# A change to a kernel

A Trainium2 kernel in raw Bass. Each change is traced through the code before it is run; then its result is given, and at the end why.

## The inputs

From the reference program:

~~~python
D_MODEL = 1024
BATCH = 1
SEQ = 512
DEPTH = 1
CONV_WIDTH = 1024
CONV_K = 3
MLSTM_HEADS = 8
MLSTM_DQK = 128
MLSTM_DV = 128
MLSTM_CHUNK = 64
MLSTM_QK_W = MLSTM_HEADS * MLSTM_DQK
MLSTM_V_W = MLSTM_HEADS * MLSTM_DV
RMS_EPS = 1e-6
N_BRANCHES = 2
N_EXPERTS = 64
N_GROUPS = 8
TOPK_GROUPS = 4
GROUP_SCORE_TOPK = 2
TOP_K = 8
D_EXPERT = 256
D_SHARED = 256
ROUTED_SCALE = 2.5
PLE_DIM = 256
ALPHA = (2 * DEPTH) ** 0.25
BETA = (8 * DEPTH) ** -0.25
LN_EPS = 1e-5
IN_WIDTH = 3 * CONV_WIDTH + 2 * MLSTM_QK_W + 2 * MLSTM_V_W + 2 * MLSTM_HEADS + N_BRANCHES * D_MODEL
kernel_name = 'hybrid_conv_mlstm_moe_deepnorm'
_drawn_inputs = setup_inputs
def setup_inputs(seed: int = 0) -> dict:
    key = jax.random.key(seed)
    ks = jax.random.split(key, 32)
    def nrm(k, shape, scale):
        return jax.random.normal(k, shape, jnp.float32) * scale
    H = MLSTM_HEADS
    return {
        'x': nrm(ks[0], (BATCH, SEQ, D_MODEL), 1.0),
        'p': nrm(ks[1], (DEPTH, BATCH, SEQ, PLE_DIM), 1.0),
        'w_in': nrm(ks[2], (DEPTH, D_MODEL, IN_WIDTH), D_MODEL ** -0.5),
        'conv_w': nrm(ks[3], (DEPTH, CONV_K, CONV_WIDTH), CONV_K ** -0.5),
        'b_igate': nrm(ks[4], (DEPTH, H), 0.1),
        'b_fgate': jnp.linspace(3.0, 6.0, H, dtype=jnp.float32)[None, :] + nrm(ks[5], (DEPTH, H), 0.1),
        'mlstm_norm_g': 1.0 + nrm(ks[6], (DEPTH, MLSTM_V_W), 0.02),
        'w_branch_a': nrm(ks[7], (DEPTH, CONV_WIDTH, D_MODEL), BETA * CONV_WIDTH ** -0.5),
        'w_branch_b': nrm(ks[8], (DEPTH, MLSTM_V_W, D_MODEL), BETA * MLSTM_V_W ** -0.5),
        'w_out': nrm(ks[9], (DEPTH, D_MODEL, D_MODEL), BETA * D_MODEL ** -0.5),
        'ln1_g': 1.0 + nrm(ks[10], (DEPTH, D_MODEL), 0.02),
        'ln1_b': nrm(ks[11], (DEPTH, D_MODEL), 0.02),
        'w_router': nrm(ks[12], (DEPTH, D_MODEL, N_EXPERTS), D_MODEL ** -0.5),
        'router_bias': nrm(ks[13], (DEPTH, N_EXPERTS), 0.01),
        'w_exp_gate': nrm(ks[14], (DEPTH, N_EXPERTS, D_MODEL, D_EXPERT), D_MODEL ** -0.5),
        'w_exp_up': nrm(ks[15], (DEPTH, N_EXPERTS, D_MODEL, D_EXPERT), D_MODEL ** -0.5),
        'w_exp_down': nrm(ks[16], (DEPTH, N_EXPERTS, D_EXPERT, D_MODEL), BETA * D_EXPERT ** -0.5),
        'w_sh_gate': nrm(ks[17], (DEPTH, D_MODEL, D_SHARED), D_MODEL ** -0.5),
        'w_sh_up': nrm(ks[18], (DEPTH, D_MODEL, D_SHARED), D_MODEL ** -0.5),
        'w_sh_down': nrm(ks[19], (DEPTH, D_SHARED, D_MODEL), BETA * D_SHARED ** -0.5),
        'w_ple_gate': nrm(ks[20], (DEPTH, D_MODEL, D_MODEL), D_MODEL ** -0.5),
        'w_ple_proj': nrm(ks[21], (DEPTH, PLE_DIM, D_MODEL), BETA * PLE_DIM ** -0.5),
        'ln2_g': 1.0 + nrm(ks[22], (DEPTH, D_MODEL), 0.02),
        'ln2_b': nrm(ks[23], (DEPTH, D_MODEL), 0.02),
    }
def setup_inputs(seed=0):
    import zlib
    import numpy as np
    out = dict(_drawn_inputs(seed))
    spreads = {}
    factors = {'b_igate': 64.0, 'mlstm_norm_g': 4.488, 'ln2_g': 7.997, 'ln2_b': 8.225}
    for name, (base, spread) in spreads.items():
        noise = np.random.default_rng([zlib.crc32(name.encode()), seed]).standard_normal(out[name].shape)
        drawn = base * np.exp(spread * noise) if base else spread * noise
        out[name] = __import__('jax').numpy.asarray(drawn.astype(out[name].dtype))
    for name, factor in factors.items():
        out[name] = (out[name] * factor).astype(out[name].dtype)
    return out
~~~

## The kernel

This version passes the check below. Parts that the changes do not touch are left out, as marked.

~~~python
from contextlib import ExitStack
import concourse.bass as bass
from concourse import mybir
F32 = mybir.dt.float32
F32R = mybir.dt.float32r
I32 = mybir.dt.int32
BF16 = mybir.dt.bfloat16
ALU = mybir.AluOpType
ACT = mybir.ActivationFunctionType
AX_X = mybir.AxisListType.X
P = 128
KB = 1024
class Chain:
    def __init__(self, eng, sem):
        self.eng, self.sem, self.base, self.step = eng, sem, 0, 0
    def link(self, ins):
        ins.then_inc(self.sem, 1)
        self.step += 1
        self.eng.wait_ge(self.sem, self.base + self.step)
# ... lines 20 to 35 left out
def hybrid_layer(nc, x, p, w_in, conv_w, b_igate, b_fgate, norm_g, w_a, w_b, w_out, ln1_g, ln1_b,
                 w_router, router_bias, w_eg, w_eu, w_ed, w_sg, w_su, w_sd, w_pg, w_pp, ln2_g, ln2_b, out):
    _, SEQ, D = x.shape
# ... lines 39 to 41 left out
    E = w_eg.shape[1]
    F = w_eg.shape[3]
    NT = SEQ // P
    KD = D // P
    KF = F // P
    ALPHA = 2.0 ** 0.25
    TOP_K, TOP_GROUPS, ROUTED_SCALE = 8, 4, 2.5
    OOB = 4096
# ... lines 50 to 68 left out
    with ExitStack() as ctx:
        def sem(name):
            return ctx.enter_context(nc.semaphore(name))
# ... lines 72 to 74 left out
        split_hi = at("split_hi", 0, [P, 3, 2048], F32R)
        split_lo = at("split_lo", 24, [P, 3, 2048], F32R)
        raw = at("raw", 48, [P, 6, 2048])
# ... lines 78 to 84 left out
        R = 96
# ... lines 86 to 100 left out
        C = R + 108
        ident = at("ident", C, [P, P])
# ... lines 103 to 127 left out
        T = R + 48
# ... lines 129 to 133 left out
        before = at("before", T + 5, [P, 8, 8])
# ... lines 135 to 151 left out
        route_cols = at("route_cols", R + 96, [P, NT, E + 2, 4], F32R)
        slot_of = at("slot_of", R + 100.25, [P, NT, E + 2])
        one_hot = at("one_hot", R + 101.3125, [P, NT, P], F32R)
        ex_h = at("ex_h", R + 104, [P, F])
        exT_hi = at("exT_hi", R + 105, [P, KF, P], F32R)
        exT_lo = at("exT_lo", R + 106, [P, KF, P], F32R)
        split_hi_b = at("split_hi_b", R + 32, [P, 3, 2048], F32R)
        split_lo_b = at("split_lo_b", R + 56, [P, 3, 2048], F32R)
        xg = [at(f"xg{b}", R + 4 * b, [P, D]) for b in range(2)]
        xgT_hi = at("xgT_hi", R + 8, [P, KD, P], F32R)
        xgT_lo = at("xgT_lo", R + 12, [P, KD, P], F32R)
        y_out = [at(f"y_out{b}", R + 80 + 4 * b, [P, D]) for b in range(2)]
        iota_row = at("iota_row", C + 2.25, [P, P])
# ... lines 165 to 168 left out
        tok_idx = [at(f"tok_idx{b}", o + 0.0625 * (1 + b), [P, 1], I32) for b in range(2)]
        dst_idx = [at(f"dst_idx{b}", o + 0.0625 * (3 + b), [P, 1], I32) for b in range(2)]
        ln_s = at("ln_s", C + 3.5625, [P, 8, NT])
        counts = at("counts", C + 3.6875, [P, 2])
        counts_i = at("counts_i", C + 3.71875, [P, 1], I32)
# ... lines 174 to 176 left out
        gate_all = at("gate_all", R + 103.59375, [P, E + 2])
# ... lines 178 to 180 left out
        parts = [at(f"parts{j}", 32 * j, [P, 8, D]) for j in range(3)]
        tail_s = [at(f"tail_s{j}", R + 32 + 4 * j, [P, D]) for j in range(4)]
        x1_dram = nc.dram_tensor("x1_rows", (SEQ, D), F32, kind="Internal").ap()
        y_dram = nc.dram_tensor("expert_rows", (TOP_K * SEQ, D), F32, kind="Internal").ap()
        bank = [ctx.enter_context(nc.psum_tensor(f"bank{i}", [P, 512], F32)) for i in range(8)]
# ... lines 186 to 226 left out
        ya_hi_done = sem("ya_hi_done")
        ya_lo_done = sem("ya_lo_done")
        a_done = sem("a_done")
        g_done = sem("g_done")
        mixa_done = sem("mixa_done")
        yb_done = sem("yb_done")
        ybh_done = sem("ybh_done")
        ybl_done = sem("ybl_done")
        og_done = sem("og_done")
        mix_done = sem("mix_done")
# ... lines 237 to 242 stand in the diff
        lists_written = sem("lists_written")
        ln_loaded = sem("ln_loaded")
        x1_loaded = sem("x1_loaded")
        rb_loaded = sem("rb_loaded")
        ln2_loaded = sem("ln2_loaded")
        x1_stored = sem("x1_stored")
        out_stored = sem("out_stored")
        resid_done = sem("resid_done")
        bn_done = sem("bn_done")
        seed_in = sem("seed_in")
# ... lines 253 to 274 left out
        tables_done = sem("tables_done")
# ... lines 276 to 283 left out
        xgT_ready = sem("xgT_ready")
        xgTh_done = sem("xgTh_done")
        xgTl_done = sem("xgTl_done")
        gu_ready = sem("gu_ready")
        silu_done = sem("silu_done")
        h_done = sem("h_done")
        exT_ready = sem("exT_ready")
        exTh_done = sem("exTh_done")
        exTl_done = sem("exTl_done")
        y_ready = sem("y_ready")
        y_done = sem("y_done")
# ... lines 295 to 309 stand in the diff
            sp.dma_start(x_in[:], x_tok).then_inc(x_loaded, 16)
            sp.dma_start(wg_raw[:], win_r[:, :, GATES:GATES + 2 * HEADS]).then_inc(small_loaded, 16)
            sp.dma_start(param_rows[0:24, :], conv_w[0].rearrange("j (m c) -> (j m) c", c=P)).then_inc(small_loaded, 16)
            sp.dma_start(param_rows[24:32, :], norm_g[0].rearrange("(m c) -> m c", c=P)).then_inc(small_loaded, 16)
            sp.dma_start(bias_if[:, 0:1], b_igate[0].rearrange("(h a) -> h a", a=1)).then_inc(small_loaded, 16)
            sp.dma_start(bias_if[:, 1:2], b_fgate[0].rearrange("(h a) -> h a", a=1)).then_inc(small_loaded, 16)
            def load(turn, s, src, cols=None, slots=3):
                n = turn.piece(s)
                slot = s % 3
                if not isinstance(n, int):
                    sp.wait_ge(lo_done, n - 2)
                    sp.sem_inc(loads_issued, 1)
                elif n >= 3:
                    sp.wait_ge(lo_done, n - 2)
                dst = raw[:, slot, 0:src.shape[1] * src.shape[2]].rearrange("p (k n) -> p k n", k=src.shape[1])
                sp.dma_start(dst, src).then_inc(raw_full[slot], 16)
            def cols_of(w, first, i):
                return w[:, :, bass.ds(first + COLS * i, COLS)]
            def load_a(i):
                t = Turn(0, 6, i)
                for s, name in enumerate(["q", "k", "v", "c_in", "c_val", "c_out"]):
                    load(t, s, cols_of(win_r, COL[name], i))
            load_a(0)
            sp.dma_start(p_in[:], p_tok).then_inc(p_loaded, 16)
            with sp.Fori(1, 4) as i:
                load_a(i)
            with sp.Fori(0, 4) as i:
# ... lines 337 to 340 left out
            with sp.Fori(0, 4) as i:
                t = Turn(36, 3, i)
                load(t, 0, cols_of(wpp_r, 0, i))
                load(t, 1, cols_of(win_r, MERGE + D, i))
                load(t, 2, cols_of(wb_t, 0, i))
            b, use = Turn(45, 3, 0).tile(3)
            sp.wait_ge(acc_full[b], use + 1)
            sp.dma_start(x1[:], x_tok).then_inc(x1_loaded, 16)
            sp.dma_start(r_bias[:], router_bias[0:1, :].broadcast_to([P, E])).then_inc(rb_loaded, 16)
            def load_at(n, src, slot):
                if n >= 3:
                    sp.wait_ge(lo_done, n - 2)
                dst = raw[:, slot, 0:src.shape[1] * src.shape[2]].rearrange("p (k n) -> p k n", k=src.shape[1])
                sp.dma_start(dst, src).then_inc(raw_full[slot], 16)
            for n in range(4):
                load_at(48 + n, wo_t[:, :, COLS * n:COLS * (n + 1)], n % 3)
                if n == 2:
                    sp.wait_ge(mixl_done, KD)
                    sp.dma_start(ln_g[:], ln1_g[0:1, :].broadcast_to([P, D])).then_inc(ln_loaded, 16)
                    sp.dma_start(ln_b[:], ln1_b[0:1, :].broadcast_to([P, D])).then_inc(ln_loaded, 16)
# ... lines 361 to 363 left out
            for tt in range(NT):
                sp.wait_ge(x1_done, tt + 1)
                sp.dma_start(x1_dram[P * tt:P * (tt + 1), :], x1[:, tt, :]).then_inc(x1_stored, 16)
# ... lines 367 to 369 left out
            def load_expert(i, b, first=False):
                e = 2 * i + b
                for s, w in enumerate((w_eg, w_eu, w_ed)):
                    n = 60 + 3 * e + s
                    back = 2 if first and b == 0 else 5
                    sp.wait_ge(lo_done, n - back)
                    if not isinstance(i, int):
                        sp.sem_inc(loads_issued, 1)
                    src = w[0].rearrange("e (p k) n -> p e (k n)", p=P)[:, bass.ds(e, 1), :]
                    sp.dma_start(raw[:, 3 * b + s:3 * b + s + 1, :], src).then_inc(raw_full[3 * b + s], 16)
            for b in range(2):
                load_expert(0, b, first=True)
            with sp.Fori(1, E // 2) as i:
                for b in range(2):
                    load_expert(i, b)
            sp.wait_ge(y_ready, E)
# ... lines 386 to 391 stand in the diff
                    sp.wait_ge(part_done, 1)
                sp.dma_start(parts[tt % 3][:], rows[tt]).then_inc(part_loaded[tt], 16)
            out_tok = out[0].rearrange("(t p) d -> p t d", p=P)
            for tt in range(NT):
                sp.wait_ge(out_done, tt + 1)
                sp.dma_start(out_tok[:, tt, :], y_acc[:, tt, :]).then_inc(out_stored, 16)
            sp.wait_ge(out_stored, 16 * NT)
        @block.gpsimd
        def _(pool):
            ch = Chain(pool, pool_chain)
            nc.gpsimd.memset(one_col[:], 1.0).then_inc(consts_made, 1)
            ch.link(nc.gpsimd.memset(ones_f[:], 1.0))
            ch.link(nc.gpsimd.memset(ident[:], 0.0))
            nc.gpsimd.affine_select(out=ident[:], in_=ident[:], compare_op=ALU.not_equal, fill=1.0, base=0,
# ... lines 406 to 409 left out
            with pool.Fori(0, 4) as i:
                for hl in range(2):
                    for a in range(NT):
# ... lines 413 to 415 left out
                        nc.gpsimd.tensor_tensor(blk, blk, causal[:], ALU.mult).then_inc(mask_done, 1)
# ... lines 417 to 419 left out
            nc.gpsimd.iota(iota_t[:, 0, :], pattern=[[P, NT]], base=-OOB, channel_multiplier=1).then_inc(iota_done, 1)
            nc.gpsimd.iota(iota_t[:, 1, :], pattern=[[TOP_K * P, NT]], base=-OOB, channel_multiplier=TOP_K).then_inc(iota_done, 1)
            for tt in range(NT):
                pool.wait_ge(x1_norm, tt + 1)
                nc.gpsimd.tensor_tensor(x1[:, tt, :], x1[:, tt, :], ln_b[:], ALU.add).then_inc(x1_done, 1)
# ... lines 425 to 427 left out
            for b in range(2):
                nc.gpsimd.memset(xg[b][:], 0.0).then_inc(xg_clear, 1)
            gathered, scattered = (gathered0, gathered1), (scattered0, scattered1)
            def gather(b):
                nc.gpsimd.indirect_dma_start(out=xg[b][:], out_offset=None, in_=x1_dram,
                                             in_offset=bass.IndirectOffsetOnAxis(ap=tok_idx[b][:, 0:1], axis=0),
                                             bounds_check=SEQ - 1, oob_is_err=False).then_inc(gathered[b], 16)
            def scatter(b):
                nc.gpsimd.indirect_dma_start(out=y_dram, in_=y_out[b][:], in_offset=None,
                                             out_offset=bass.IndirectOffsetOnAxis(ap=dst_idx[b][:, 0:1], axis=0),
                                             bounds_check=TOP_K * SEQ - 1, oob_is_err=False).then_inc(scattered[b], 16)
            pool.wait_ge(xg_clear, 2)
            pool.sem_inc(y_free, 2)
# ... lines 441 to 443 left out
            def expert_io(i, b, last=False):
                e = 2 * i + b
                if not last:
                    pool.wait_ge(idx_done, e + 3)
                    pool.wait_ge(xgT_ready, e + 1)
                    pool.sem_inc(pool_tick, 1)
                    gather(b)
                pool.wait_ge(dst_done, e + 1)
                pool.wait_ge(y_done, 2 * e + 3)
                pool.sem_inc(pool_tick, 1)
                scatter(b)
                pool.wait_ge(scattered[b], 16 * (i + 1))
                pool.sem_inc(y_free, 1)
            with pool.Fori(0, E // 2 - 1) as i:
                for b in range(2):
# ... lines 459 to 464 stand in the diff
                slot = s % 3
                n = turn.piece(s)
                act.wait_ge(raw_full[slot], 16 * (turn.third(s) + 1))
                if not (isinstance(n, int) and n < 3):
                    b, use = turn.tile(2 * (s - 3) + 1)
                    act.wait_ge(acc_full[b], use + 1)
                nc.scalar.activation(split_hi[:, slot, :], raw[:, slot, :], ACT.Copy).then_inc(hi_done, 1)
            act.sem_inc(tr_done, 1)
            act.sem_inc(y_done, 1)
            for kk in range(KD):
                act.wait_ge(xT_ready, kk + 1)
                nc.scalar.activation(xT_hi[:, kk, :], bank[kk][:], ACT.Copy).then_inc(xT_hi_done, 1)
                if kk == 0:
                    act.wait_ge(small_loaded, 16 * 5)
                    nc.scalar.activation(wg_hi[:], wg_raw[:], ACT.Copy).then_inc(wg_split, 1)
            for s in range(3):
                hi(Turn(0, 3, 0), s)
            for kk in range(KF):
                act.wait_ge(xT_ready, KD + kk + 1)
                nc.scalar.activation(pT_hi[:, kk, :], bank[kk][:], ACT.Copy).then_inc(xT_hi_done, 1)
# ... lines 485 to 491 left out
            with act.Fori(0, 4) as i:
                t = Turn(0, 6, i)
                def evac(tile, out_, free=True, **kw):
                    b, use = t.tile(tile)
                    act.wait_ge(acc_full[b], use + 1)
                    return nc.scalar.activation(out_, bank[b][:], ACT.Copy, **kw)
# ... lines 498 to 518 left out
                def head_back(hl):
                    act.wait_ge(tr_ready, 2 * i + hl + 1)
                    nc.scalar.activation(hT[:, bass.ds(2 * i + hl, 1), :],
                                         MB[:].rearrange("p (a n) -> p a n", a=1), ACT.Copy).then_inc(tr_done, 1)
# ... lines 523 to 536 left out
                nc.scalar.activation(yaT_hi[:, bass.ds(2 * i, 1), :], conv_c[:, 0:1, :], ACT.Copy).then_inc(ya_hi_done, 1)
# ... lines 538 to 540 left out
                nc.scalar.activation(yaT_hi[:, bass.ds(2 * i + 1, 1), :], conv_c[:, 1:2, :], ACT.Copy).then_inc(ya_hi_done, 1)
                head_back(1)
                hi(t, 8)
            with act.Fori(0, 4) as i:
                t = Turn(24, 3, i)
                for m in range(2):
# ... lines 547 to 549 left out
                    nc.scalar.activation(branch[:, m, :], bank[b][:], ACT.Copy).then_inc(acc_free[b], 1)
# ... lines 551 to 562 left out
                for m in range(2):
                    act.wait_ge(yb_done, 2 * i + m + 1)
                    nc.scalar.activation(ybT_hi[:, bass.ds(2 * i + m, 1), :], yb_tmp[:, m:m + 1, :], ACT.Copy).then_inc(ybh_done, 1)
            act.wait_ge(mixa_done, 2 + KD)
            with act.Fori(0, 4) as i:
                t = Turn(36, 3, i)
                for m in range(2):
                    b, use = t.tile(m)
                    act.wait_ge(acc_full[b], use + 1)
                    nc.scalar.activation(ple_proj[:, 2 * m:2 * m + 2, bass.ds(COLS * i, COLS)],
                                         bank[b][:].rearrange("p (t n) -> p t n", t=2), ACT.Copy).then_inc(acc_free[b], 1)
# ... lines 574 to 579 left out
                for m in range(2):
                    act.wait_ge(mix_done, 2 * i + m + 1)
                    nc.scalar.activation(mix_hi[:, bass.ds(2 * i + m, 1), :], branch[:, m:m + 1, :], ACT.Copy).then_inc(mixh_done, 1)
                hi(t, 5)
            def hi_at(n, free=None, width=2048):
# ... lines 585 to 587 left out
                nc.scalar.activation(split_hi[:, n % 3, 0:width], raw[:, n % 3, 0:width], ACT.Copy).then_inc(hi_done, 1)
# ... lines 589 to 598 left out
            for tt in range(NT):
                act.wait_ge(x1_done, tt + 1)
                nc.scalar.activation(y_acc[:, tt, :], x1[:, tt, :], ACT.Copy, scale=ALPHA).then_inc(y_init, 1)
            for kk in range(KD):
                act.wait_ge(x1T_ready, kk + 1)
                nc.scalar.activation(x1T_hi[:, kk, :], bank[3 + kk % 5][:], ACT.Copy).then_inc(x1T_hi_done, 1)
            hi_at(55, (router_ready, 1))
            nc.scalar.activation(scores_s[:].rearrange("p t e -> p (t e)"), bank[0][:, 0:NT * E], ACT.Sigmoid).then_inc(scores_done, 1)
            for tt in range(NT):
# ... lines 608 to 610 left out
                nc.scalar.activation(sh_s[:], bank[3 + tt][:, 0:F], ACT.Silu).then_inc(sh_silu, 1)
            for kk in range(KF):
                act.wait_ge(shT_ready, kk + 1)
                nc.scalar.activation(shT_hi[:, kk, :], bank[7 if kk == 0 else 2][:], ACT.Copy).then_inc(shT_hi_done, 1)
# ... lines 615 to 626 left out
            sets_hi = (split_hi, split_hi_b)
            def expert_hi(i, b, s):
# ... lines 629 to 631 left out
                nc.scalar.activation(sets_hi[o][:, s, :], raw[:, slot, :], ACT.Copy).then_inc(hi_done, 1)
            def gathered_hi(count, half):
                act.wait_ge(xgT_ready, count)
                nc.scalar.activation(xgT_hi[:, 4 * half:4 * half + 4, :].rearrange("p k n -> p (k n)"), bank[2 + half][:],
                                     ACT.Copy).then_inc(xgTh_done, 1)
            for half in range(2):
                gathered_hi(1, half)
            act.wait_ge(ple_done, 16)
            def expert_act(i, b, last=False):
# ... lines 641 to 645 left out
                nc.scalar.activation(ex_h[:], bank[0][:, 0:F], ACT.Silu).then_inc(silu_done, 1)
                if not last:
                    for half in range(2):
                        gathered_hi(e + 2, half)
                act.wait_ge(exT_ready, e + 1)
                nc.scalar.activation(exT_hi[:].rearrange("p k n -> p (k n)"), bank[4][:, 0:KF * P], ACT.Copy).then_inc(exTh_done, 1)
                if not last:
                    expert_hi(i, b, 2)
                act.wait_ge(y_ready, e + 1)
                act.wait_ge(y_free, e + 1)
                for half in range(2):
                    nc.scalar.activation(y_out[b][:, 512 * half:512 * (half + 1)], bank[6 + half][:], ACT.Copy).then_inc(y_done, 1)
            with act.Fori(0, E // 2 - 1) as i:
                for b in range(2):
# ... lines 660 to 665 stand in the diff
            ch = Chain(dve, dve_chain)
            def lo(turn, s):
                slot = s % 3
                dve.wait_ge(hi_done, turn.piece(s) + 1)
                nc.vector.tensor_tensor(split_lo[:, slot, :], raw[:, slot, :], split_hi[:, slot, :].bitcast(F32),
                                        ALU.subtract).then_inc(lo_done, 1)
            for s_, n_ in ((ya_lo_done, 1), (mixa_done, 2), (ybl_done, 2)):
                dve.sem_inc(s_, n_)
            dve.memset(conv_u[:, :, 0:2], 0.0).then_inc(consts_made, 1)
            dve.memset(v_ext[:, :, :, DH:DH + 2], 1.0).then_inc(consts_made, 1)
            for kk in range(KD):
                dve.wait_ge(xT_hi_done, kk + 1)
                nc.vector.tensor_tensor(xT_lo[:, kk, :], bank[kk][:], xT_hi[:, kk, :].bitcast(F32), ALU.subtract).then_inc(xT_lo_done, 1)
            dve.wait_ge(wg_split, 1)
            nc.vector.tensor_tensor(wg_lo[:], wg_raw[:], wg_hi[:].bitcast(F32), ALU.subtract).then_inc(wg_split, 1)
# ... lines 681 to 687 left out
            ch.link(nc.vector.tensor_scalar(i_pre[:], bank[3][0:HEADS, :], bias_if[:, 0:1], None, ALU.add))
            ch.link(nc.vector.tensor_scalar(f_pre[:], bank[4][0:HEADS, :], bias_if[:, 1:2], None, ALU.add))
            nc.vector.scalar_tensor_tensor(nabs[:], f_pre[:], -1.0, f_pre[:], ALU.mult, ALU.max).then_inc(gate_step, 1)
            dve.wait_ge(gate_fn, 2)
            ch.link(nc.vector.scalar_tensor_tensor(logf[:], f_pre[:], 0.0, nabs[:], ALU.min, ALU.subtract))
            ch.link(nc.vector.tensor_tensor_scan(tmp[:], logf[:], logf[:], 0.0, ALU.add, ALU.bypass))
            ch.link(nc.vector.tensor_tensor(i_pre[:], i_pre[:], tmp[:], ALU.subtract))
            ch.link(nc.vector.tensor_tensor_scan(run_max[:], i_pre[:], i_pre[:], 0.0, ALU.max, ALU.bypass))
            nc.vector.tensor_tensor(run_sum[:], tmp[:], run_max[:], ALU.add).then_inc(gate_step, 1)
# ... lines 697 to 700 left out
            for kk in range(KF):
                dve.wait_ge(xT_hi_done, KD + kk + 1)
                nc.vector.tensor_tensor(pT_lo[:, kk, :], bank[kk][:], pT_hi[:, kk, :].bitcast(F32), ALU.subtract).then_inc(xT_lo_done, 1)
            with dve.Fori(0, 4) as i:
                ch.enter_loop(i, 30)
                t = Turn(0, 6, i)
                h_of = lambda hl: bass.ds(2 * i + hl, 1)
# ... lines 708 to 711 left out
                def select_max(hl):
                    nc.vector.tensor_scalar(max_sel[:, hl, :], run_max[:], ident[0:HEADS, h_of(hl)], None, ALU.mult).then_inc(sel_done, 1)
                def exponents(hl):
                    dve.wait_ge(mb_ready, 2 * i + hl + 1)
                    for a in range(NT):
                        nc.vector.tensor_scalar(decay[:, hl, SEG[a]:SEG[a] + SEQ - P * a], MB[:, P * a:SEQ],
                                                g_tok[:, a, h_of(hl)], 0.0, ALU.subtract, ALU.max).then_inc(arg_done, 1)
                def scores(hl):
                    dve.wait_ge(s_ready, 2 * i + hl + 1)
                    dve.wait_ge(mask_done, 8 * i + 4 * hl + 4)
                    for a in range(NT):
                        b, c0 = S_PLACE[a]
                        seg = decay[:, hl, SEG[a]:SEG[a] + SEQ - P * a]
                        nc.vector.tensor_tensor(seg, b[:, c0:c0 + SEQ - P * a], seg, ALU.mult).then_inc(pt_done, 1)
                def normalise(hl):
# ... lines 727 to 734 left out
                    nc.vector.tensor_scalar(hs[:, 4, :], hs[:, 3, :], RMS_EPS, None, ALU.add).then_inc(ln_in, 1)
# ... lines 736 to 741 left out
                    for j in range(NT):
                        b, c0 = NUM_PLACE[j]
                        nc.vector.tensor_scalar(head_out[:, j, :], b[:, c0:c0 + DH], hs[:, 8, j:j + 1], None, ALU.mult).then_inc(head_done, 1)
                lo(t, 3)
                lo(t, 4)
                for m in range(2):
                    src, free = acc(4 + m)
                    nc.vector.tensor_copy(v_ext[:, 2 * m:2 * m + 2, :, 0:DH], src.rearrange("p (t h d) -> p t h d", t=2, h=2)).then_inc(free, 1)
# ... lines 750 to 755 left out
                def gate_in(m):
                    src, free = acc(8 + m)
                    b, use = t.tile(6 + m)
                    dve.wait_ge(acc_free[b], use + 2)
                    nc.vector.tensor_tensor(conv_u[:, m, 2:SEQ + 2], src, conv_c[:, m, :], ALU.mult).then_inc(free, 1)
# ... lines 761 to 773 left out
                def gate_out(m):
                    src, free = acc(10 + m)
                    nc.vector.tensor_tensor(conv_c[:, m, :], src, conv_c[:, m, :], ALU.mult).then_inc(free, 1)
                def ya_lo(m):
                    dve.wait_ge(ya_hi_done, 2 * i + m + 1)
                    nc.vector.tensor_tensor(yaT_lo[:, bass.ds(2 * i + m, 1), :], conv_c[:, m:m + 1, :],
                                            yaT_hi[:, bass.ds(2 * i + m, 1), :].bitcast(F32), ALU.subtract).then_inc(ya_lo_done, 1)
# ... lines 781 to 794 left out
            with dve.Fori(0, 4) as i:
# ... lines 796 to 798 left out
                for m in range(2):
                    ready(t, 2 + m)
                    nc.vector.tensor_tensor(mixed_a[:, c(m), :], branch[:, m:m + 1, :], merge_g[:, m:m + 1, :], ALU.mult).then_inc(mixa_done, 1)
                lo(t, 4)
                for m in range(2):
                    ready(t, 4 + m)
                    nc.vector.scalar_tensor_tensor(yb_tmp[:, m:m + 1, :], hT[:, c(m), :], params[:, bass.ds(2 * i + m + 24, 1)],
                                                   yb_tmp[:, m:m + 1, :], ALU.mult, ALU.mult).then_inc(yb_done, 1)
                lo(t, 5)
                for m in range(2):
                    dve.wait_ge(ybh_done, 2 * i + m + 1)
                    nc.vector.tensor_tensor(ybT_lo[:, c(m), :], yb_tmp[:, m:m + 1, :], ybT_hi[:, c(m), :].bitcast(F32), ALU.subtract).then_inc(ybl_done, 1)
            with dve.Fori(0, 4) as i:
# ... lines 812 to 815 left out
                for m in range(2):
# ... lines 817 to 819 left out
                    nc.vector.tensor_tensor(branch[:, m, :], bank[b][:], merge_g[:, m, :], ALU.mult).then_inc(acc_free[b], 1)
                    dve.wait_ge(acc_free[b], use + 2)
                    nc.vector.tensor_tensor(branch[:, m:m + 1, :], branch[:, m:m + 1, :], mixed_a[:, c(m), :], ALU.add).then_inc(mix_done, 1)
                for m in range(2):
                    dve.wait_ge(mixh_done, 2 * i + m + 1)
                    nc.vector.tensor_tensor(mix_lo[:, c(m), :], branch[:, m:m + 1, :], mix_hi[:, c(m), :].bitcast(F32), ALU.subtract).then_inc(mixl_done, 1)
                lo(t, 5)
            def lo_at(n, width=2048):
                dve.wait_ge(hi_done, n + 1)
                nc.vector.tensor_tensor(split_lo[:, n % 3, 0:width], raw[:, n % 3, 0:width],
                                        split_hi[:, n % 3, 0:width].bitcast(F32), ALU.subtract).then_inc(lo_done, 1)
# ... lines 831 to 834 left out
            def rstd(k):
                nc.vector.tensor_scalar(ln_s[:, 0, :], bn_mv[:, :, 1], LN_EPS, None, ALU.add).then_inc(seed_in, 1)
# ... lines 837 to 844 left out
            for s in range(4):
                for m in range(2):
# ... lines 847 to 849 left out
                    nc.vector.scalar_tensor_tensor(blk, blk, ALPHA, bank[b][:].rearrange("p (t n) -> p t n", t=2),
                                                   ALU.mult, ALU.add).then_inc(acc_free[b], 1)
# ... lines 852 to 857 left out
            for tt in range(NT):
                ch.link(nc.vector.tensor_scalar(x1[:, tt, :], x1[:, tt, :], bn_mv[:, tt, 0:1], ln_s[:, 4, tt:tt + 1], ALU.subtract, ALU.mult))
                nc.vector.tensor_tensor(x1[:, tt, :], x1[:, tt, :], ln_g[:], ALU.mult).then_inc(x1_norm, 1)
# ... lines 861 to 868 left out
            for kk in range(KD):
                dve.wait_ge(x1T_hi_done, kk + 1)
                nc.vector.tensor_tensor(x1T_lo[:, kk, :], bank[3 + kk % 5][:], x1T_hi[:, kk, :].bitcast(F32), ALU.subtract).then_inc(x1T_lo_done, 1)
# ... lines 872 to 909 left out
            def tables():
# ... lines 911 to 915 left out
                nc.vector.tensor_copy(counts_i[:], counts[:, 0:1]).then_inc(tables_done, 1)
            for tt in range(NT):
                dve.wait_ge(sh_silu, tt + 1)
                nc.vector.tensor_tensor(sh_h[tt][:], bank[3 + tt][:, F:2 * F], sh_s[:], ALU.mult).then_inc(sh_done, 1)
            tables()
            for kk in range(KF):
                dve.wait_ge(shT_hi_done, kk + 1)
                nc.vector.tensor_tensor(shT_lo[:, kk, :], bank[7 if kk == 0 else 2][:], shT_hi[:, kk, :].bitcast(F32), ALU.subtract).then_inc(shT_lo_done, 1)
            dve.wait_ge(y_init, NT)
            for half in range(2):
                for tt in range(NT):
                    k = NT * half + tt
                    dve.wait_ge(shd_ready, k + 1)
                    blk = y_acc[:, tt, 512 * half:512 * (half + 1)]
                    nc.vector.tensor_tensor(blk, bank[3 + tt][:], blk, ALU.add).then_inc(shd_done, 1)
# ... lines 931 to 934 left out
            def one_hot_of(e):
                where = slot_of[:, :, bass.ds(e, 1)].broadcast_to([P, NT, P])
                rows = iota_row[:].rearrange("p (a n) -> p a n", a=1).broadcast_to([P, NT, P])
                nc.vector.tensor_tensor(one_hot[:], rows, where, ALU.is_equal).then_inc(hot_done, 1)
            def slot_lists(b, e, count):
                dve.wait_ge(idx_ready, count)
                nc.vector.tensor_scalar(dst_all[:, bass.ds(e, 1)], bank[5][:, 1:2], float(OOB), None, ALU.add).then_inc(lists_written, 1)
                nc.vector.tensor_reduce(gate_all[:, bass.ds(e, 1)], bank[5][:, 2:4], AX_X, ALU.add).then_inc(lists_written, 1)
                nc.vector.tensor_scalar(tok_idx[b][:], bank[5][:, 0:1], float(OOB), None, ALU.add).then_inc(idx_done, 1)
            for n in range(4):
                for m in range(2):
# ... lines 946 to 948 left out
                    nc.vector.tensor_tensor(s_, s_, ple_proj[:, 2 * m:2 * m + 2, COLS * n:COLS * (n + 1)], ALU.mult).then_inc(ple_done, 1)
                    dve.wait_ge(ple_done, 2 * k + 1)
                    blk = y_acc[:, 2 * m:2 * m + 2, COLS * n:COLS * (n + 1)]
                    nc.vector.tensor_tensor(blk, blk, s_, ALU.add).then_inc(ple_done, 1)
# ... lines 953 to 956 left out
            sets = ((split_hi, split_lo), (split_hi_b, split_lo_b))
            def expert_lo(i, b, s):
                e, o = 2 * i + b, 1 - b
                dve.wait_ge(hi_done, 60 + 3 * e + s + 4)
                nc.vector.tensor_tensor(sets[o][1][:, s, :], raw[:, 3 * o + s, :], sets[o][0][:, s, :].bitcast(F32), ALU.subtract).then_inc(lo_done, 1)
            def gathered_lo(count, half):
                dve.wait_ge(xgTh_done, count)
                nc.vector.tensor_tensor(xgT_lo[:, 4 * half:4 * half + 4, :].rearrange("p k n -> p (k n)"), bank[2 + half][:],
                                        xgT_hi[:, 4 * half:4 * half + 4, :].rearrange("p k n -> p (k n)").bitcast(F32), ALU.subtract).then_inc(xgTl_done, 1)
            for half in range(2):
                gathered_lo(half + 1, half)
            def expert_dve(i, b, last=False, tables_ahead=True):
# ... lines 969 to 972 left out
                nc.vector.tensor_copy(dst_idx[b][:], dst_all[:, bass.ds(e, 1)]).then_inc(dst_done, 1)
# ... lines 974 to 977 left out
                nc.vector.scalar_tensor_tensor(ex_h[:], bank[0][:, F:2 * F], gate_all[:, bass.ds(e, 1)], ex_h[:], ALU.mult, ALU.mult).then_inc(h_done, 1)
                if tables_ahead:
                    slot_lists(b, e + 2, e + 3)
                if not last:
                    for half in range(2):
                        gathered_lo(2 * e + 3 + half, half)
                dve.wait_ge(exTh_done, e + 1)
                nc.vector.tensor_tensor(exT_lo[:].rearrange("p k n -> p (k n)"), bank[4][:, 0:KF * P],
                                        exT_hi[:].rearrange("p k n -> p (k n)").bitcast(F32), ALU.subtract).then_inc(exTl_done, 1)
                if not last:
                    expert_lo(i, b, 2)
            with dve.Fori(0, E // 2 - 1) as i:
                for b in range(2):
# ... lines 991 to 996 stand in the diff
                    ch.link(nc.vector.tensor_tensor(y_acc[:, tt, :], y_acc[:, tt, :], parts[tt % 3][:, k, :], ALU.add))
                moments(y_acc, tt)
                if tt == 0:
                    dve.sem_inc(part_done, 1)
            rstd(2)
            dve.wait_ge(ln2_loaded, 32)
            for tt in range(NT):
                ch.link(nc.vector.tensor_scalar(y_acc[:, tt, :], y_acc[:, tt, :], bn_mv[:, tt, 0:1], ln_s[:, 4, tt:tt + 1], ALU.subtract, ALU.mult))
                ch.link(nc.vector.tensor_tensor(y_acc[:, tt, :], y_acc[:, tt, :], tail_s[0][:], ALU.mult))
                nc.vector.tensor_tensor(y_acc[:, tt, :], y_acc[:, tt, :], tail_s[1][:], ALU.add).then_inc(out_done, 1)
        @block.tensor
        def _(pe):
            def product(out_, stat, mov, first, last):
                nc.tensor.matmul(out_, stat[0], mov[0], start=first, stop=False)
                nc.tensor.matmul(out_, stat[0], mov[1], start=False, stop=False)
                return nc.tensor.matmul(out_, stat[1], mov[0], start=False, stop=last)
# ... lines 1013 to 1016 left out
            def weights_at(s, c0, n):
                return split_hi[:, s % 3, c0:c0 + n], split_lo[:, s % 3, c0:c0 + n]
            def channel_tile(turn, s, m, data, steps=KD):
# ... lines 1020 to 1022 left out
                for k in range(steps):
                    mm = product(bank[b][:], weights_at(s, COLS * k + P * m, P), (data[0][:, k, :], data[1][:, k, :]),
                                 k == 0, k == steps - 1)
                mm.then_inc(acc_full[b], 1)
            def token_tile(turn, s, m, data, steps=KD):
# ... lines 1028 to 1030 left out
                for t2 in range(2):
                    tok = slice((2 * m + t2) * P, (2 * m + t2 + 1) * P)
                    for k in range(steps):
                        mm = product(bank[b][:, COLS * t2:COLS * (t2 + 1)], (data[0][:, k, tok], data[1][:, k, tok]),
# ... lines 1035 to 1039 left out
            for kk in range(KD):
                for tt in range(NT):
                    mm = nc.tensor.transpose(bank[kk][:, P * tt:P * (tt + 1)],
                                             x_in[:, tt, :].rearrange("p (d k) -> p k d", k=KD)[:, kk, :], ident[:])
# ... lines 1044 to 1046 left out
            for tt in range(NT):
                tok = slice(P * tt, P * (tt + 1))
                for k in range(KD):
                    mm = product(bank[2][:, 16 * tt:16 * (tt + 1)], (xT_hi[:, k, tok], xT_lo[:, k, tok]),
# ... lines 1051 to 1053 left out
            for kk in range(KF):
                for tt in range(NT):
                    mm = nc.tensor.transpose(bank[kk][:, P * tt:P * (tt + 1)],
                                             p_in[:, tt, :].rearrange("p (d k) -> p k d", k=KF)[:, kk, :], ident[:])
# ... lines 1058 to 1063 left out
            nc.tensor.transpose(bank[5][:, 0:32], param_rows[:], ident[0:32, 0:32]).then_inc(gates_ready, 1)
# ... lines 1065 to 1071 left out
            pe.wait_ge(xT_lo_done, KD + KF)
            for b in range(3):
                pe.sem_inc(acc_free[b], 1)
# ... lines 1075 to 1186 left out
            pe.wait_ge(shT_lo_done, KF)
            for half in range(2):
                for tt in range(NT):
# ... lines 1190 to 1192 left out
                    for k in range(KF):
                        mm = product(bank[3 + tt][:], (shT_hi[:, k, tok], shT_lo[:, k, tok]),
                                     weights_at(53, D * k + 512 * half, 512), k == 0, k == KF - 1)
                    mm.then_inc(shd_ready, 1)
            def slot_products(e, count):
                pe.wait_ge(hot_done, count)
                for tt in range(NT):
                    mm = nc.tensor.matmul(bank[5][:, 0:4], one_hot[:, tt, :], route_cols[:, tt, bass.ds(e, 1), :].rearrange("p a c -> p (a c)"),
                                          start=(tt == 0), stop=(tt == NT - 1))
                mm.then_inc(idx_ready, 1)
            def turn_rows(b, gathers):
                pe.wait_ge((gathered0, gathered1)[b], gathers)
                for k in range(KD):
                    mm = nc.tensor.transpose(bank[2 + k // 4][:, P * (k % 4):P * (k % 4 + 1)],
                                             xg[b][:].rearrange("p (d k) -> p k d", k=KD)[:, k, :], ident[:])
                mm.then_inc(xgT_ready, 1)
            pe.wait_ge(tables_done, 1)
            for n in range(4):
                pe.wait_ge(lo_done, 57 + n)
                for m in range(2):
# ... lines 1213 to 1215 left out
                    for t2 in range(2):
                        tok = slice((2 * m + t2) * P, (2 * m + t2 + 1) * P)
                        for kk in range(KD):
                            mm = product(bank[k % 3][:, COLS * t2:COLS * (t2 + 1)], (x1T_hi[:, kk, tok], x1T_lo[:, kk, tok]),
# ... lines 1220 to 1227 left out
            sets = ((split_hi, split_lo), (split_hi_b, split_lo_b))
            def expert_pe(i, b, last=False, tables_ahead=True):
# ... lines 1230 to 1233 left out
                for k in range(KD):
                    mm = product(bank[0][:], (xgT_hi[:, k, :], xgT_lo[:, k, :]),
                                 (whi[:, 0:2, F * k:F * (k + 1)], wlo[:, 0:2, F * k:F * (k + 1)]), k == 0, k == KD - 1)
# ... lines 1237 to 1242 left out
                for k in range(KF):
                    mm = nc.tensor.transpose(bank[4][:, P * k:P * (k + 1)], ex_h[:].rearrange("p (d k) -> p k d", k=KF)[:, k, :], ident[:])
                mm.then_inc(exT_ready, 1)
                pe.wait_ge(exTl_done, e + 1)
                pe.wait_ge(lo_done, 60 + 3 * e + 3)
                pe.wait_ge(y_done, 2 * e + 1)
                for half in range(2):
                    for k in range(KF):
                        mm = product(bank[6 + half][:], (exT_hi[:, k, :], exT_lo[:, k, :]),
                                     (whi[:, 2, D * k + 512 * half:D * k + 512 * (half + 1)],
                                      wlo[:, 2, D * k + 512 * half:D * k + 512 * (half + 1)]), k == 0, k == KF - 1)
                mm.then_inc(y_ready, 1)
            with pe.Fori(0, E // 2 - 1) as i:
                for b in range(2):
# ... lines 1257 to 1262 stand in the diff
def kernel(**inputs):
    import numpy as _np
    import concourse.bacc as _bacc
    from concourse import mybir as _mybir
    from concourse.bass_utils import run_bass_kernel_spmd as _run
    nc = _bacc.Bacc("TRN2", target_bir_lowering=False, num_devices=1)
    arrays, args = {}, []
    for name in _INS:
        a = _np.ascontiguousarray(inputs[name])
        arrays[f"in_{name}_dram"] = a
# ... lines 1273 to 1278 left out
~~~

## The check

Each version is built for the chip and then run in the instruction-level simulator with its race detector on. The run must end, and the outputs must be finite and agree with the reference within bounds. A version can fail by a data race, a semaphore race, a deadlock, NaN or inf, wrong values, a read of memory that it has not written, or a refusal by the build. The simulator fills memory that was never written with NaN and refuses most reads of bytes that still belong to an earlier tile. The race detector takes semaphore waits and drains, with what follows from them, as order. Queue order serves between TensorE's matmuls and transposes, except in the row-tile case below; on another engine it does not order a compute instruction's write after an earlier compute instruction's read, whatever the distance. It also counts as data races, when nothing orders them, two engines on one PSUM bank and 32-partition quadrant, reads included; two matmuls from different row tiles of one tiling mode into one bank and quadrant; and two Pool instructions in which different Q7 cores both read or both write the same 16 partitions, the cores being counted from each operand's start partition. A wait on an engine's compute instruction covers its earlier compute instructions. Most reads of SBUF or PSUM bytes last written under another tensor's name are refused, padding included.

## Change 1, to the kernel above

~~~diff
--- before.py
+++ after.py
@@ -237,6 +237,27 @@
         mixh_done = sem("mixh_done")
         mixl_done = sem("mixl_done")
         loads_issued = sem("loads_issued")
+        rounds_over = sem("rounds_over")
+        over_done = sem("over_done")
+        over_loaded = sem("over_loaded")
+        over_hi = sem("over_hi")
+        over_lo = sem("over_lo")
+        over_hot = sem("over_hot")
+        over_lists_ready = sem("over_lists_ready")
+        over_lists = sem("over_lists")
+        over_gathered = sem("over_gathered")
+        over_turned = sem("over_turned")
+        over_xh = sem("over_xh")
+        over_xl = sem("over_xl")
+        over_gu = sem("over_gu")
+        over_silu = sem("over_silu")
+        over_h = sem("over_h")
+        over_exT = sem("over_exT")
+        over_exh = sem("over_exh")
+        over_exl = sem("over_exl")
+        over_y = sem("over_y")
+        over_copied = sem("over_copied")
+        over_scattered = sem("over_scattered")
         ple_ready = [sem(f"ple_ready{j}") for j in range(3)]
         part_loaded = [sem(f"part_loaded{j}") for j in range(4)]
         y_free = sem("y_free")
@@ -295,15 +316,17 @@
         pool_tick = sem("pool_tick")
         iota_done = sem("iota_done")
         xg_clear = sem("xg_clear")
-        over_step = sem("over_step")
-        over_load = sem("over_load")
-        part_a = sem("part_a")
         part_done = sem("part_done")
-        ln2_done = sem("ln2_done")
         out_done = sem("out_done")
-        norm2 = sem("norm2")
-        router_used = sem("router_used")
-        banks_free = sem("banks_free")
+        def further_rounds(eng, block_of, before=None):
+            eng.wait_ge(tables_done, 1)
+            load_max = eng.value_load(counts_i[0:1, 0:1], min_val=0, max_val=SEQ)
+            for r in range(1, NT):
+                with eng.If(load_max > P * r):
+                    if before:
+                        before(r)
+                    with eng.Fori(0, E) as e:
+                        block_of(e, r, e + (E * (r - 1) + 1))
         block = ctx.enter_context(nc.Block())
         @block.sync
         def _(sp):
@@ -386,6 +409,14 @@
             sp.dma_start(tail_s[0][:], ln2_g[0:1, :].broadcast_to([P, D])).then_inc(ln2_loaded, 16)
             sp.dma_start(tail_s[1][:], ln2_b[0:1, :].broadcast_to([P, D])).then_inc(ln2_loaded, 16)
             sp.wait_ge(y_free, 2 + E)
+            def over_sp(e, r, n):
+                for s, w in enumerate((w_eg, w_eu, w_ed)):
+                    sp.wait_ge(over_done, n)
+                    sp.sem_inc(loads_issued, 1)
+                    src = w[0].rearrange("e (p k) n -> p e (k n)", p=P)[:, bass.ds(e, 1), :]
+                    sp.dma_start(raw[:, s:s + 1, :], src).then_inc(over_loaded, 16)
+            further_rounds(sp, over_sp)
+            sp.wait_ge(rounds_over, 1)
             rows = y_dram.rearrange("(t p k) d -> t p k d", t=NT, p=P)
             for tt in range(NT):
                 if tt == 3:
@@ -459,6 +490,23 @@
                     expert_io(i, b)
             for b in range(2):
                 expert_io(E // 2 - 1, b, last=True)
+            def over_pool(e, r, n):
+                pool.wait_ge(over_lists, n)
+                pool.wait_ge(over_done, n)
+                pool.sem_inc(pool_tick, 1)
+                nc.gpsimd.indirect_dma_start(out=xg[0][:], out_offset=None, in_=x1_dram,
+                                             in_offset=bass.IndirectOffsetOnAxis(ap=tok_idx[0][:, 0:1], axis=0),
+                                             bounds_check=SEQ - 1, oob_is_err=False).then_inc(over_gathered, 16)
+                pool.wait_ge(over_copied, 2 * n)
+                pool.sem_inc(pool_tick, 1)
+                nc.gpsimd.indirect_dma_start(out=y_dram, in_=y_out[0][:], in_offset=None,
+                                             out_offset=bass.IndirectOffsetOnAxis(ap=dst_idx[0][:, 0:1], axis=0),
+                                             bounds_check=TOP_K * SEQ - 1, oob_is_err=False).then_inc(over_scattered, 16)
+                pool.wait_ge(over_scattered, 16 * n)
+                pool.sem_inc(over_done, 1)
+            pool.sem_inc(over_done, 1)
+            further_rounds(pool, over_pool)
+            pool.sem_inc(rounds_over, 1)
         @block.scalar
         def _(act):
             def hi(turn, s):
@@ -660,6 +708,22 @@
                     expert_act(i, b)
             for b in range(2):
                 expert_act(E // 2 - 1, b, last=(b == 1))
+            def over_act(e, r, n):
+                for s in range(3):
+                    act.wait_ge(over_loaded, 48 * n)
+                    nc.scalar.activation(split_hi[:, s, :], raw[:, s, :], ACT.Copy).then_inc(over_hi, 1)
+                act.wait_ge(over_turned, n)
+                for half in range(2):
+                    nc.scalar.activation(xgT_hi[:, 4 * half:4 * half + 4, :].rearrange("p k n -> p (k n)"), bank[2 + half][:],
+                                         ACT.Copy).then_inc(over_xh, 1)
+                act.wait_ge(over_gu, n)
+                nc.scalar.activation(ex_h[:], bank[0][:, 0:F], ACT.Silu).then_inc(over_silu, 1)
+                act.wait_ge(over_exT, n)
+                nc.scalar.activation(exT_hi[:].rearrange("p k n -> p (k n)"), bank[4][:, 0:KF * P], ACT.Copy).then_inc(over_exh, 1)
+                act.wait_ge(over_y, n)
+                for half in range(2):
+                    nc.scalar.activation(y_out[0][:, 512 * half:512 * (half + 1)], bank[6 + half][:], ACT.Copy).then_inc(over_copied, 1)
+            further_rounds(act, over_act)
             rsqrt_act(2)
         @block.vector
         def _(dve):
@@ -991,6 +1055,31 @@
                     expert_dve(i, b)
             for b in range(2):
                 expert_dve(E // 2 - 1, b, last=(b == 1), tables_ahead=False)
+            def over_shift(r):
+                dve.wait_ge(over_done, E * (r - 1) + 1)
+                ch.link(nc.vector.tensor_scalar(iota_row[:], iota_row[:], float(P), None, ALU.add))
+            def over_dve(e, r, n):
+                dve.wait_ge(over_done, n)
+                where = slot_of[:, :, bass.ds(e, 1)].broadcast_to([P, NT, P])
+                rows = iota_row[:].rearrange("p (a n) -> p a n", a=1).broadcast_to([P, NT, P])
+                nc.vector.tensor_tensor(one_hot[:], rows, where, ALU.is_equal).then_inc(over_hot, 1)
+                dve.wait_ge(over_lists_ready, n)
+                for idx, c in ((tok_idx[0], 0), (dst_idx[0], 1)):
+                    nc.vector.tensor_scalar(idx[:], bank[5][:, c:c + 1], float(OOB), None, ALU.add).then_inc(lists_written, 1)
+                nc.vector.tensor_reduce(gate_all[:, E:E + 1], bank[5][:, 2:4], AX_X, ALU.add).then_inc(over_lists, 1)
+                for s in range(3):
+                    dve.wait_ge(over_hi, 3 * n)
+                    nc.vector.tensor_tensor(split_lo[:, s, :], raw[:, s, :], split_hi[:, s, :].bitcast(F32), ALU.subtract).then_inc(over_lo, 1)
+                dve.wait_ge(over_xh, 2 * n)
+                for half in range(2):
+                    nc.vector.tensor_tensor(xgT_lo[:, 4 * half:4 * half + 4, :].rearrange("p k n -> p (k n)"), bank[2 + half][:],
+                                            xgT_hi[:, 4 * half:4 * half + 4, :].rearrange("p k n -> p (k n)").bitcast(F32), ALU.subtract).then_inc(over_xl, 1)
+                dve.wait_ge(over_silu, n)
+                nc.vector.scalar_tensor_tensor(ex_h[:], bank[0][:, F:2 * F], gate_all[:, E:E + 1], ex_h[:], ALU.mult, ALU.mult).then_inc(over_h, 1)
+                dve.wait_ge(over_exh, n)
+                nc.vector.tensor_tensor(exT_lo[:].rearrange("p k n -> p (k n)"), bank[4][:, 0:KF * P],
+                                        exT_hi[:].rearrange("p k n -> p (k n)").bitcast(F32), ALU.subtract).then_inc(over_exl, 1)
+            further_rounds(dve, over_dve, before=over_shift)
             for tt in range(NT):
                 dve.wait_ge(part_loaded[tt], 16)
                 for k in range(8):
@@ -1257,6 +1346,35 @@
                     expert_pe(i, b)
             for b in range(2):
                 expert_pe(E // 2 - 1, b, last=(b == 1), tables_ahead=False)
+            def over_pe(e, r, n):
+                pe.wait_ge(over_hot, n)
+                for tt in range(NT):
+                    mm = nc.tensor.matmul(bank[5][:, 0:4], one_hot[:, tt, :], route_cols[:, tt, bass.ds(e, 1), :].rearrange("p a c -> p (a c)"),
+                                          start=(tt == 0), stop=(tt == NT - 1))
+                mm.then_inc(over_lists_ready, 1)
+                pe.wait_ge(over_gathered, 16 * n)
+                for k in range(KD):
+                    mm = nc.tensor.transpose(bank[2 + k // 4][:, P * (k % 4):P * (k % 4 + 1)],
+                                             xg[0][:].rearrange("p (d k) -> p k d", k=KD)[:, k, :], ident[:])
+                mm.then_inc(over_turned, 1)
+                pe.wait_ge(over_lo, 3 * n)
+                pe.wait_ge(over_xl, 2 * n)
+                for k in range(KD):
+                    mm = product(bank[0][:], (xgT_hi[:, k, :], xgT_lo[:, k, :]),
+                                 (split_hi[:, 0:2, F * k:F * (k + 1)], split_lo[:, 0:2, F * k:F * (k + 1)]), k == 0, k == KD - 1)
+                mm.then_inc(over_gu, 1)
+                pe.wait_ge(over_h, n)
+                for k in range(KF):
+                    mm = nc.tensor.transpose(bank[4][:, P * k:P * (k + 1)], ex_h[:].rearrange("p (d k) -> p k d", k=KF)[:, k, :], ident[:])
+                mm.then_inc(over_exT, 1)
+                pe.wait_ge(over_exl, n)
+                for half in range(2):
+                    for k in range(KF):
+                        mm = product(bank[6 + half][:], (exT_hi[:, k, :], exT_lo[:, k, :]),
+                                     (split_hi[:, 2, D * k + 512 * half:D * k + 512 * (half + 1)],
+                                      split_lo[:, 2, D * k + 512 * half:D * k + 512 * (half + 1)]), k == 0, k == KF - 1)
+                mm.then_inc(over_y, 1)
+            further_rounds(pe, over_pe)
 _INS = ['x', 'p', 'w_in', 'conv_w', 'b_igate', 'b_fgate', 'mlstm_norm_g', 'w_branch_a', 'w_branch_b', 'w_out',
         'ln1_g', 'ln1_b', 'w_router', 'router_bias', 'w_exp_gate', 'w_exp_up', 'w_exp_down', 'w_sh_gate',
         'w_sh_up', 'w_sh_down', 'w_ple_gate', 'w_ple_proj', 'ln2_g', 'ln2_b']
~~~

### Trace

1. The diff, hunk by hunk.
- Hunk 1 adds 21 semaphores, `rounds_over` to `over_scattered`.
- Hunk 2 removes seven names (`over_step`, `over_load`, `part_a`, `ln2_done`, `norm2`, `router_used`, `banks_free`). It adds `further_rounds`: a wait on `tables_done`, a `value_load` of `counts_i[0:1, 0:1]`, and for r = 1..3 an `If(load_max > P * r)` around a `Fori(0, E)`.
- Hunk 3 (SP) loads `raw` slots 0..2 on `over_loaded`, then waits `rounds_over` before the `parts` loads.
- Hunk 4 (Pool) gathers into `xg[0]`, scatters from `y_out[0]`, and increments `over_done` and `rounds_over`.
- Hunk 5 (ACT) writes `split_hi` from `raw`, and `xgT_hi`, `ex_h`, `exT_hi`, `y_out[0]` from banks 2, 3, 0, 4, 6, 7.
- Hunk 6 (DVE) shifts `iota_row` by 128, and writes `one_hot`, `tok_idx[0]`, `dst_idx[0]`, `gate_all[:, E]`, the lo halves and `ex_h`.
- Hunk 7 (PE) writes banks 5, 2, 3, 0, 4, 6, 7.

2. Are the removed names still used? None of the seven appears in a printed line, and the diff removes no wait with them. A wait left in an unprinted line would have needed a matching increment, which is not printed either. The printed code shows no use of them.

3. Does the semaphore count fit? It grows by 21 − 7 = 14. The declarations span old lines 189 to 306, about 120 lines, some of them lists of 3 to 6. That puts the total near 150. The Trainium skill, "Trainium Architecture — The Big Picture", gives 256 semaphores per NeuronCore; some of them are reserved. Lines 186 to 226 are left out, so the exact total cannot be formed. The printed part shows no overflow.

4. The `value_load` runs on all five engines whatever the data. Who writes `counts_i` first? The DVE line `nc.vector.tensor_copy(counts_i[:], counts[:, 0:1]).then_inc(tables_done, 1)` writes all 128 partitions under that name. Every reader first runs `eng.wait_ge(tables_done, 1)`. The increment sits on the writing instruction. PE's `pe.wait_ge(tables_done, 1)` in the passing code also uses the value 1. Lines 911 to 915 are left out; with the one printed increment the read is ordered after the write. The tensor sits at C + 3.71875 KiB, 4 bytes per partition. `counts` is 8 bytes at C + 3.6875 KiB, 32 bytes earlier, so the two do not overlap. No printed line rewrites `counts_i`. Whether the builder offers `value_load` and `If` on the PE, ACT and DVE sequencers, the Trainium skill does not say.

5. Is the `If` taken? The passing kernel gives each expert one block of 128 rows: `one_hot` compares `slot_of` with `iota_row`, shape [P, P]. There are 512 × 8 = 4096 assignments over 64 experts, a mean of 64 per expert. A token with a slot of 128 or more would never be scattered. Its row of `y_dram` would stay unwritten, yet `rows[tt]` loads all 4096 rows into `parts` and adds them into `y_acc`. The version before passes with finite outputs, so no expert holds more than 128 tokens on these inputs. How `counts[:, 0:1]` is formed is left out. If it is the largest load, as the name `load_max` and `max_val=SEQ` state, then `load_max > 128` is false, and so are the tests against 256 and 384. All three blocks are skipped on every engine.

6. The path with the blocks skipped.
- Pool ends the last `expert_io` with `pool.wait_ge(scattered[b], 16 * (i + 1))` and `pool.sem_inc(y_free, 1)`. It then increments `over_done` to 1, loads the value and increments `rounds_over` to 1.
- SP has passed `sp.wait_ge(y_free, 2 + E)` = 66 and waits `rounds_over` ≥ 1, which has one increment only. No other increment can meet that wait.
- Pool's new wait needs only `tables_done`, set long before, so no cycle forms.
- ACT goes on to `rsqrt_act(2)`, DVE to `part_loaded[tt]`, and PE ends. `iota_row` is unchanged because `over_shift` is inside the `If`.
This path adds only sequencer work.

7. The bodies still have to build. The index n = e + 64(r − 1) + 1 gives 1..64, 65..128 and 129..192. The largest wait values are 48 × 192 = 9216 on `over_loaded` and 3072 on `over_gathered`; these are register expressions like `16 * (i + 1)` in the loops above.
- Pool touches only SBUF and DRAM.
- Each DVE instruction has at most one PSUM tensor input: `bank[5]`, `bank[2 + half]`, `bank[0]`, `bank[4]`.
- `gate_all` is [P, E + 2], so column 64 exists.
- The bank 0 product has a moving operand of 2 × 256 = 512 columns, one bank.
- `ch.link` in `over_shift` sits inside a conditional, while `ch.step` advances at trace time. With the block skipped, the chain semaphore receives no increment for those three links.

8. That last point needs following. `link` runs `ins.then_inc(self.sem, 1)`, `self.step += 1`, then `wait_ge(self.sem, self.base + self.step)`. `further_rounds` traces `before(r)` for r = 1, 2, 3, so `step` rises by 3 in Python. Call S the value of `base + step` before the rounds; `dve_chain` holds S at run time. With the three `If` blocks skipped it stays at S. The next link is `ch.link(nc.vector.tensor_tensor(y_acc[:, tt, :], y_acc[:, tt, :], parts[tt % 3][:, k, :], ALU.add))` for tt = 0, k = 0. It raises the semaphore to S + 1 and then waits for S + 3 + 1 = S + 4. Only DVE's own links increment `dve_chain` in the printed code, and DVE is stopped at this wait. The diff context and the printed kernel show `further_rounds(dve, over_dve, before=over_shift)` followed directly by `for tt`, `dve.wait_ge(part_loaded[tt], 16)`, `for k in range(8)` and the link, with no line that resets `base` or `step`. The rest of `Chain` (lines 20 to 35) is left out, but none of its other methods is called between these lines. The wait is never met.

9. Could taken blocks rescue the count? All three would have to run, which needs `load_max > 384`. With one taken the wait is S + 4 against S + 2. Step 5 shows none taken if the count is the largest load. The shortfall holds in every case except three taken blocks.

10. What follows from the stall. `part_done` is incremented only after tt = 0 finishes, so SP stops at `sp.wait_ge(part_done, 1)` for tt = 3. `out_done` never rises and no output is stored. ACT's `rsqrt_act(2)` has no seed from `rstd(2)`.

11. Faults inside the bodies, for completeness. In `over_act` the `split_hi` write waits 48n, the full count of three loads, and SP issues the next loads only after `over_done` ≥ n + 1. `over_done` n follows scatter, `over_copied`, `over_y`, and so all PE reads of round n − 1. At n = 1 it follows the last scatter of the main loop. The order holds there, and the bodies do not run.

12. Weighing. The build has an open risk in `value_load` and `If` on every engine, which the printed lines do not decide; the operands checked are legal. The skipped path has no unordered access before the final sum. The miscount of step 8 is certain on every schedule once the blocks are skipped: DVE waits for `dve_chain` ≥ S + 4 with the value at S + 1. The forecast is a deadlock at the first `y_acc` addition after `further_rounds`.

Verdict before the run: it deadlocks (chance of passing: 5 in 100).

### Result

The version deadlocked.

~~~text
DeadlockException: Deadlock detected!
simulate(): machine quiescent with 18 timeline(s) still parked — deadlock:
  core 0 I-1343: parked on SemWait { wait: SyncWait { sync_type: semaphore, id: 198, ant_name: Some("seed_in"), wait_mode: sem_ge_imm, wait_value: Some(2), wait_reg: None }, receive_overhead_ns: 8 }
  core 0 I-2460: parked on SemWait { wait: SyncWait { sync_type: semaphore, id: 126, ant_name: Some("dve_chain"), wait_mode: sem_ge_imm, wait_value: Some(233), wait_reg: None }, receive_overhead_ns: 7 }
  core 0 I-518: parked on SemWait { wait: SyncWait { sync_type: semaphore, id: 244, ant_name: Some("part_done"), wait_mode: sem_ge_imm, wait_value: Some(1), wait_reg: None }, receive_overhead_ns: 0 }
[cut]
~~~

## Trying a fix

Step 8 found this fault: I-2460 is parked on `dve_chain` for 233, its S + 4, so S is 229. I-518 on `part_done` and I-1343 on `seed_in` follow; the other entries are cut. The conditional shift needs its own count, outside `ch.step`.

~~~diff
--- before.py
+++ after.py
@@ -240,4 +240,5 @@
         rounds_over = sem("rounds_over")
         over_done = sem("over_done")
+        over_shifted = sem("over_shifted")
         over_loaded = sem("over_loaded")
         over_hi = sem("over_hi")
@@ -1058,5 +1059,6 @@
             def over_shift(r):
                 dve.wait_ge(over_done, E * (r - 1) + 1)
-                ch.link(nc.vector.tensor_scalar(iota_row[:], iota_row[:], float(P), None, ALU.add))
+                nc.vector.tensor_scalar(iota_row[:], iota_row[:], float(P), None, ALU.add).then_inc(over_shifted, 1)
+                dve.wait_ge(over_shifted, r)
             def over_dve(e, r, n):
                 dve.wait_ge(over_done, n)
~~~

With the blocks skipped, the chain count stays at 229 and the next link waits for 230, which it supplies itself. In a taken round r, the earlier rounds were taken too, so `over_shifted` reaches r exactly. The risks are one more semaphore, with `part_done` already at id 244, and a fault in the tail that the deadlock hid. Both look small, since the tail is otherwise unchanged. Chance of passing: 88 in 100.

The patched version passed the check.

The run confirms that the chain's later waits are met once the shift is off it, and that one more semaphore fits; the patched version was not run on a chip. The patch cures the fault and gives up nothing: the shift is still waited for inside its own block. The wait on `over_shifted` in a taken block was likely not exercised, so its count rests on the code.

## Why change 1 failed

The deciding rule comes from the code: `Chain.link` runs `self.step += 1` while the kernel is traced, but `then_inc(self.sem, 1)` fires only when the instruction executes. Before the change, the printed links stood in no `If` and in no `Fori`, so for them the two counts agreed. A chip would hang too: the Trainium skill, "Debugging Trainium Hangs", lists unsatisfiable semaphore waits as a cause of hangs.

The trace in hindsight. Step 8 decided the case and holds. Step 10 holds for the two further waits that the message shows.

Steps 2, 3, 4, 5 and 8 rested partly on left-out lines: the semaphore declarations, `tables()` and the rest of `Chain`.

The runs settle that `value_load` and `If` build on all five engines and that the semaphores fit, with one more in the patched version. The deadlock shows that at least one block was skipped, but not how many. The orderings of step 11 stay unconfirmed, since those bodies were likely not run.

To carry over. When code is placed under a run-time `If`, check whether it advances a wait counter kept in Python at trace time. Every later wait built from that counter then depends on increments that a skipped block never makes.
